# A change to a kernel

A Trainium2 kernel in raw Bass. Each change is traced through the code before it is run; then its result is given, and at the end why.

## The inputs

From the reference program:

~~~python
D_MODEL = 1024
BATCH = 1
SEQ = 1024
DEPTH = 1
DEC_BATCH = 8
DEC_SEQ = 4
PAST_LEN = 8192
PAGE_SIZE = 128
D_CONV = D_MODEL // 2
D_POOL = D_MODEL - D_CONV
D_MIX = D_CONV + D_POOL
CONV_WIDTH = 31
CONV_CTX = CONV_WIDTH - 1
CONV_HEADS = 8
POOL_WINDOWS = (2, 4, 8, 16)
N_POOL_GROUPS = len(POOL_WINDOWS)
POOL_GROUP = D_POOL // N_POOL_GROUPS
POOL_CTX = max(POOL_WINDOWS) - 1
N_MEM = 256
X_HEADS = 4
X_HEAD_DIM = D_MODEL // X_HEADS
D_FF = 4 * D_MODEL
LN_EPS = 1e-5
DN_ALPHA = (2.0 * DEPTH) ** 0.25
DN_BETA = (8.0 * DEPTH) ** -0.25
kernel_name = "hybrid_conv_pool_xattn_decoder_step"
_drawn_inputs = setup_inputs
def setup_inputs(seed: int = 0) -> dict:
    key = jax.random.key(seed)
    ks = iter(jax.random.split(key, 40))
    nrm = lambda shape, scale: jax.random.normal(next(ks), shape, jnp.float32) * scale
    d_in = 2 * D_CONV + D_POOL
    return {
        "x_prompt": nrm((BATCH, SEQ, D_MODEL), 1.0),
        "x_sample": nrm((DEC_BATCH, DEC_SEQ, D_MODEL), 1.0),
        "mem_prompt": nrm((BATCH, N_MEM, D_MODEL), 1.0),
        "cache_mem_k": nrm((DEPTH, DEC_BATCH, N_MEM, X_HEADS, X_HEAD_DIM), 1.0),
        "cache_mem_v": nrm((DEPTH, DEC_BATCH, N_MEM, X_HEADS, X_HEAD_DIM), DN_BETA),
        "state_conv": nrm((DEPTH, DEC_BATCH, CONV_CTX, D_CONV), 0.5),
        "state_pool": nrm((DEPTH, DEC_BATCH, POOL_CTX, D_POOL), 1.0),
        "w_in": nrm((DEPTH, D_MODEL, d_in), D_MODEL ** -0.5),
        "b_in": nrm((DEPTH, d_in), 0.02),
        "conv_w": nrm((DEPTH, CONV_WIDTH, D_CONV), CONV_WIDTH ** -0.5),
        "conv_b": nrm((DEPTH, D_CONV), 0.02),
        "gn_g": 1.0 + nrm((DEPTH, D_CONV), 0.02),
        "gn_b": nrm((DEPTH, D_CONV), 0.02),
        "pool_w": nrm((DEPTH, N_POOL_GROUPS, POOL_GROUP, POOL_GROUP), POOL_GROUP ** -0.5),
        "pool_scale": 1.0 + nrm((DEPTH, D_POOL), 0.1),
        "w_out": nrm((DEPTH, D_MIX, D_MODEL), D_MIX ** -0.5 * DN_BETA),
        "ln1_g": 1.0 + nrm((DEPTH, D_MODEL), 0.02),
        "ln1_b": nrm((DEPTH, D_MODEL), 0.02),
        "xq_w": nrm((DEPTH, D_MODEL, D_MODEL), D_MODEL ** -0.5),
        "xk_w": nrm((DEPTH, D_MODEL, D_MODEL), D_MODEL ** -0.5),
        "xv_w": nrm((DEPTH, D_MODEL, D_MODEL), D_MODEL ** -0.5 * DN_BETA),
        "xo_w": nrm((DEPTH, D_MODEL, D_MODEL), D_MODEL ** -0.5 * DN_BETA),
        "ln2_g": 1.0 + nrm((DEPTH, D_MODEL), 0.02),
        "ln2_b": nrm((DEPTH, D_MODEL), 0.02),
        "w1": nrm((DEPTH, D_MODEL, D_FF), D_MODEL ** -0.5),
        "b1": nrm((DEPTH, D_FF), 0.02),
        "w2": nrm((DEPTH, D_FF, D_MODEL), D_FF ** -0.5 * DN_BETA),
        "b2": nrm((DEPTH, D_MODEL), 0.02),
        "ln3_g": 1.0 + nrm((DEPTH, D_MODEL), 0.02),
        "ln3_b": nrm((DEPTH, D_MODEL), 0.02),
    }
def setup_inputs(seed=0):
    import zlib
    import numpy as np
    out = dict(_drawn_inputs(seed))
    spreads = {}
    factors = {'b_in': 2.689,
     'conv_b': 6.293,
     'gn_g': 21.4,
     'gn_b': 22.128,
     'ln1_g': 2.729,
     'ln1_b': 2.741,
     'ln2_g': 2.706,
     'ln2_b': 2.747,
     'b1': 4.62,
     'b2': 18.826,
     'ln3_g': 7.581,
     'ln3_b': 8.015,
     'pool_scale': 3.84}
    for name, (base, spread) in spreads.items():
        noise = np.random.default_rng([zlib.crc32(name.encode()), seed]).standard_normal(out[name].shape)
        drawn = base * np.exp(spread * noise) if base else spread * noise
        out[name] = __import__('jax').numpy.asarray(drawn.astype(out[name].dtype))
    for name, factor in factors.items():
        out[name] = (out[name] * factor).astype(out[name].dtype)
    return out
~~~

## The kernel

This version passes the check below. Parts that the changes do not touch are left out, as marked.

~~~python
from contextlib import ExitStack
import concourse.bass as bass
from concourse import mybir
P = 128
D = 1024
NB = D // P
TP = 1024
SB, ST = 8, 4
TS = SB * ST
T = TP + TS
D_CONV = 512
CB = D_CONV // P
# ... lines 13 to 16 left out
PCTX = 15
NMEM = 256
HEADS = 4
FF = 4096
# ... lines 21 to 30 left out
SLAB = NB * P
# ... lines 32 to 34 left out
DPEXT = ST + PCTX
BLK = 2 * T
S_IN, S_K, S_V, S_E1, S_E2, S_XQ, S_XO, S_FF = 0, 12, 20, 28, 32, 36, 44, 54
# ... lines 38 to 40 left out
NSLAB = S_FF + FFG * 2 * GB
GROWS = 3 * 2 * CB
# ... lines 43 to 49 left out
NPAR = _at
NCONST = 3 * P
# ... lines 52 to 57 stand in the diff
SCORE, TURNED, VALUES, DSCORE, DTURNED, DPICK = (6, 7, 0), (1, 4), (2, 5), 3, 5, 2
BY_CHUNK = {2: 0}
UP = FF // P
S_ST = S_FF + UP
GROUPS, UNITS = 6, 4
NU = GROUPS * UNITS
LAST = NSLAB - NB
# ... lines 65 to 72 stand in the diff
DEC_SLOT = [1 + n % 2 for n in range(8)] + [(n + 1) % 3 for n in range(8)]
def mapped(banks):
# ... lines 75 to 97 left out
def decoder_step(nc, hidden, xT, memT, slabs, pool_w, params, consts, conv_state, pool_state, dec_kv,
# ... lines 99 to 105 left out
    O_XH = BASE
    O_XL = O_XH + NB * T * 4
    O_Q = O_XL + NB * T * 4
    O_W = O_Q + NB * BLK * 4
    O_KV = O_W + 6 * SLAB * 4
# ... lines 111 to 114 left out
    def at(name, shape, dt, offset):
        return nc.alloc_sbuf_tensor_at(name, shape, dt, offset=offset)
    xh = at("x_high", [P, NB, T], f32r, O_XH)
    xl = at("x_low", [P, NB, T], f32r, O_XL)
    xf = at("x_full", [P, NB, T], f32, O_XL)
    q = at("mix", [P, NB, 2, T], f32r, O_Q)
    qf = at("mix_full", [P, NB, BLK], f32, O_Q)
# ... lines 122 to 148 left out
    sums = at("window_sums", [P, 2, T], f32, O_KV)
    acc = at("ffn_sum", [P, NB, T], f32, O_KV)
    relu = at("relu", [P, 2, T], f32, O_KV + NB * T * 4)
    s3 = at("ln3_scratch", [P, 4, T], f32, O_XH)
    par = at("params", [P, NPAR], f32, O_PAR)
    con = at("consts", [P, NCONST], f32, O_CON)
    out_high = at("w_out_high", [P, 2, SLAB], f32r, O_Q + CB * BLK * 4)
    out_low = at("w_out_low", [P, 2, SLAB], f32r, O_Q + CB * BLK * 4 + 2 * SLAB * 4)
# ... lines 157 to 161 left out
    forms_high = [at(f"form_high{i}", [P, 7, 2, HT], f32r, o) for i, o in enumerate((O_Q, O_XH))]
    forms_low = [at(f"form_low{i}", [P, 7, 2, HT], f32r, o + 14 * HT * 4) for i, o in enumerate((O_Q, O_XH))]
    forms_full = [at(f"form_full{i}", [P, 7, 2, HT], f32, o + 14 * HT * 4) for i, o in enumerate((O_Q, O_XH))]
# ... lines 165 to 171 stand in the diff
    inv128, inv64, ident = con[:, 0:P], con[:, P:2 * P], con[:, 2 * P:3 * P]
    def col(name, i=0, n=1):
# ... lines 174 to 176 left out
    ps = [banks[:, b, :] for b in range(8)]
    conv_sum = banks[:, 6:8, :].rearrange("p b n -> p (b n)")
    sems = {}
    def sem(name):
        if name not in sems:
            sems[name] = ctx.enter_context(nc.semaphore(name))
        return sems[name]
    full = [sem(f"bank_full{b}") for b in range(8)]
    free = [sem(f"bank_free{b}") for b in range(8)]
    split_done, used = sem("split_done"), sem("slab_used")
    class Own:
        def __init__(self, eng, name):
            self.eng, self.sem, self.n = eng, sem(name), 0
        def done(self, ins):
            ins.then_inc(self.sem, 1)
            self.n += 1
            return self.n
        def wait(self, n=None):
            self.eng.wait_ge(self.sem, self.n if n is None else n)
        def link(self, ins):
            self.done(ins)
            self.wait()
# ... lines 199 to 209 left out
    def slab_arrived(eng, stage, n, p, c, i, last=2):
        b = 3 * p + c
        if c == last:
# ... lines 213 to 216 left out
    def halves(w, p):
        return w[:, p, :].rearrange("p (a n) -> p a n", a=2)
# ... lines 219 to 231 stand in the diff
    def by_banks(ap):
        return ap.rearrange("p (b n) -> p b n", b=2)
    def form_order(i, G):
        by_dve = i in BY_DVE_FORMS
        order = BY_DVE_FORMS if by_dve else BY_POOL_FORMS
        return sem("form_low_dve" if by_dve else "form_low_pool"), len(order) * G + order.index(i) + 1
    ctx.enter_context(nc.allow_non_contiguous_dma(reason="the state's rows are short"))
    block = ctx.enter_context(nc.Block())
    @block.sync
    def _(sp):
        def load(n, p):
            sp.dma_start(raw[:, p, :], slabs[bass.ds(n, 1)].rearrange("a p n -> p (a n)")).then_inc(sem(f"raw_in{p}"), 16)
# ... lines 244 to 285 left out
        def load_next(n):
            sp.wait_ge(split_done, n - 1)
# ... lines 288 to 293 left out
        sp.wait_ge(full[VALUES[1]], FILLED["ATT"][VALUES[1]] + 8)
        load_dec(10, 0)
        for i in range(4):
            load_next(S_XO + 4 + i)
            load_dec(11 + i, 9 + i)
# ... lines 299 to 306 stand in the diff
                for p in range(2):
                    sp.wait_ge(sem(f"hidden_out{p}"), 32)
            elif G == 1:
                sp.wait_ge(used, S_ST)
                sp.wait_ge(sem("acc_set"), NB)
                for p in range(2):
                    sp.wait_ge(sem(f"hidden_out{p}"), 64)
            else:
                sp.wait_ge(sem("st_done"), 7 * UNITS * (G - 1))
            k = 4 * G
# ... lines 317 to 323 stand in the diff
                load_next(S_FF + 4 + j)
            hidden_out(j)
            if j == 9:
                forms_in(0)
        for U in range(NU):
            sp.wait_ge(sem("w_form_low"), 7 * U + 6)
            sp.wait_ge(sem("weight_sums"), 4 * (U + 1))
            load(S_ST + U + 2, U % 2)
            if U % UNITS == 0 and U // UNITS + 1 < GROUPS:
                forms_in(U // UNITS + 1)
            if U == NU - UNITS:
# ... lines 335 to 341 stand in the diff
            load(LAST + j, j % 2)
        for c, (a, z) in enumerate(CHUNKS[:2]):
            for h in range(2):
                sp.wait_ge(sem("x_norm"), NB * (6 + c) + 4 * (h + 1))
                f = slice(4 * h, 4 * h + 4)
                sp.dma_start(yT[:, f, a:z], acc[:, f, a:z]).then_inc(sem("y_out"), 16)
        a, z = CHUNKS[2]
        for k in range(4):
            f = slice(2 * k, 2 * k + 2)
            by_act, by_dve = (sum(j < 2 * k + 2 for j in done) for done in (BY_ACT, BY_DVE))
            sp.wait_ge(sem("y_by_act"), by_act)
            if by_dve:
                sp.wait_ge(sem("y_by_dve"), by_dve)
# ... lines 355 to 363 left out
    def _(pool):
        high_done = sem("high_done")
        own = Own(pool, "pool_own")
# ... lines 367 to 369 left out
        def split(n, p, turn, own=0, slots=(wh, wl), freed=None, at=None):
# ... lines 371 to 379 left out
        def splits(lo, hi):
            with pool.Fori(lo // 2, hi // 2) as i:
                for p in range(2):
                    split(2 * i + p, p, i, MEM_SLABS if lo >= S_E1 else 0)
# ... lines 384 to 526 left out
        pool.tensor_tensor(vl[:], vf[:], vh[:].bitcast(f32), ALU.subtract).then_inc(sem("kv_low"), 1)
# ... lines 528 to 530 left out
        pool.memset(inv64, 1.0 / D).then_inc(sem("inv_d_set"), 1)
        pool.tensor_scalar(minus128[:], inv128, -1.0, None, ALU.mult).then_inc(sem("minus_set"), 1)
        def out_split_low(n):
# ... lines 534 to 536 left out
            pool.tensor_tensor(low[:, slot, :], raw[:, slot, :], high[:, slot, :].bitcast(f32), ALU.subtract).then_inc(split_done, 1)
        def squares_added(c, lo, hi):
            a, z = CHUNKS[c]
# ... lines 540 to 546 stand in the diff
            for j in range(lo, hi):
                pool.wait_ge(sem("x_norm_high"), NB * (3 * (n - 1) + c) + j + 1)
                pool.tensor_tensor(xl[:, j, a:z], xf[:, j, a:z], xh[:, j, a:z].bitcast(f32), ALU.subtract)\
# ... lines 550 to 557 stand in the diff
        squares_added(2, 3, 5)
        ln_low(1, 0, 4)
        split(37, 1, 18, MEM_SLABS, freed=S_E2 + 2)
        squares_added(2, 5, 7)
        ln_low(1, 1)
        ln_low(1, 2)
        splits(38, 44)
        for c, (a, z) in enumerate(CHUNKS):
# ... lines 566 to 569 left out
            for b in range(2):
                ins = pool.tensor_tensor(xf[:, b, a:z], xh[:, b, a:z].bitcast(f32), xl[:, b, a:z].bitcast(f32), ALU.add)
# ... lines 572 to 612 left out
        split(S_FF + 2, 0, S_FF // 2 + 1, MEM_SLABS, freed=S_XO + 7)
        ln_low(2, 2)
        split(S_FF + 3, 1, S_FF // 2 + 1, MEM_SLABS, freed=S_XO + 8)
        def form_low(G, i):
            f = forms_full[G % 2][:, i]
            pool.wait_ge(sem("form_sums"), 4 * (G + 1))
            pool.wait_ge(sem("form_high"), 7 * G + FORM_HIGHS.index(i) + 1)
            pool.tensor_tensor(forms_low[G % 2][:, i], f, forms_high[G % 2][:, i].bitcast(f32), ALU.subtract)\
                .then_inc(sem("form_low_pool"), 1)
        def w_form_low(U, i):
            f = 7 * U + i
# ... lines 624 to 657 stand in the diff
        split(LATE + 1, 1, LAST // 2, MEM_SLABS, freed=S_ST)
        for j in range(2, NB):
            pool.wait_ge(sem("late_w_high"), j - 1)
# ... lines 661 to 670 stand in the diff
        for j in BY_POOL:
            pool.tensor_tensor(acc[:, j, a:z], acc[:, j, a:z], s3[:, 2, a:z], ALU.subtract).then_inc(sem("tail_centred"), 1)
        pool.wait_ge(sem("tail_rstd"), 1)
        for i, j in enumerate(BY_POOL):
            pool.wait_ge(sem("tail_centred"), i + 1)
            pool.tensor_tensor(acc[:, j, a:z], acc[:, j, a:z], s3[:, 0, a:z], ALU.mult).then_inc(sem("tail_scaled"), 1)
    @block.tensor
    def _(pe):
# ... lines 679 to 685 left out
        def slab_chunk(stage, p, c, i, parts, a, z, ready, signal, slots=(wh, wl)):
            b = 3 * p + c
            take(b, FREED[stage][b] + i)
            for k in range(NB):
# ... lines 690 to 693 left out
                last = product(ps[b][:, 0:z - a], slots[0][:, p, w], slots[1][:, p, w], high, low, k == 0, k == NB - 1)
# ... lines 695 to 728 left out
        with pe.Fori(0, 4) as i:
            for p in range(2):
                pe.wait_ge(sem("split_half"), 2 * i + p + 1)
                take(3 * p, FREED["K"][3 * p] + i)
                for k in range(NB):
# ... lines 734 to 736 left out
                    last = product(ps[3 * p][:, 0:NMEM], wh[:, p, w], wl[:, p, w], mem[:, 0, k], mem[:, 1, k], k == 0, k == 7)
# ... lines 738 to 752 left out
        for i in range(4):
            for p in range(2):
                pe.wait_ge(sem("split_half"), S_V - S_K + 2 * i + p + 1)
                for mt in range(2):
# ... lines 757 to 763 left out
                    for k in range(4):
# ... lines 765 to 767 left out
                        last = product(ps[b][:, o:o + 256], mem[:, 0, 4 * p + k, m], mem[:, 1, 4 * p + k, m],
# ... lines 769 to 773 left out
        def half_chunk(stage, p, turn, k0, m, c, ready=None, slots=(wh, wl), pivoted=False):
# ... lines 775 to 777 left out
            for k in range(4):
# ... lines 779 to 781 left out
                last = product(ps[b][:, 0:z - a], slots[0][:, p, w], slots[1][:, p, w], *q_parts(k0 + k, a, z), k == 0,
                               k == 3 and not pivoted)
            if pivoted:
                pe.wait_ge(sem("first_round"), c + 1)
                last = pe.matmul(ps[b][:, 0:z - a], minus128[:], first_round[:, a:z], start=False, stop=True)
            last.then_inc(used if b == 5 else full[b], 1)
        def half_slab(stage, n, p, turn, k0, blocks=(0, 1), ready=None):
# ... lines 789 to 798 left out
        def gn_variances(i):
# ... lines 800 to 802 left out
            for c, (a, z) in enumerate(CHUNKS):
                row = 2 * (CB * c + i)
                w = col("half", GROWS - 2 - row, GROWS)
                last = pe.matmul(ps[6][0:GROWS, 0:z - a], w, qf[:, i, T + a:T + z], start=(i == 0 and c == 0),
# ... lines 807 to 829 left out
        half_slab("E1D", S_E1 + 3, 1, 0, CB, blocks=(1,))
        def ln_stats(n, c):
            a, z = CHUNKS[c]
            src = s
            last_square = squares[:, NB - 1, a:z] if n == 1 else src[:, 3, a:z]
            pe.wait_ge(sem("inv_d_set"), 1)
            late = n == 2 and c == 2
# ... lines 837 to 860 stand in the diff
                    pe.wait_ge(split_done, S_E2 + turn + 1)
# ... lines 862 to 878 left out
        def scores(t):
            pe.wait_ge(sem("q_low"), CHUNK_OF[t] + 1)
            for h in range(HEADS):
# ... lines 882 to 886 left out
                for k in range(2):
                    f = 2 * h + k
                    tok = slice(t * P, (t + 1) * P)
                    last = product(ps[b][:, o:o + NMEM], q[:, f, 0, tok], q[:, f, 1, tok], kh[:, f, :], kl[:, f, :],
# ... lines 891 to 893 left out
        def prob_transposes(i, hh):
            for t in range(2):
# ... lines 896 to 898 left out
                for j in range(4):
                    m = (4 * hh + j) * P
                    last = pe.transpose(ps[b][:, j * P:(j + 1) * P], prob[:, t, m:m + P], ident)
                last.then_inc(full[b], 1)
        def values(i, hh):
            pe.wait_ge(sem("prob_t_low"), 2 * (2 * i + hh) + 2)
            for f in range(4):
# ... lines 906 to 908 left out
                for mt in range(2):
                    w = slice((4 * hh + f) * P, (4 * hh + f + 1) * P)
                    j = 2 * (f // 2) + mt
                    last = product(ps[b][:, (f % 2) * 2 * P:(f % 2 + 1) * 2 * P], vh[:, mt, w], vl[:, mt, w],
# ... lines 913 to 919 left out
        def dec_scores(n):
# ... lines 921 to 925 left out
            for f in range(2):
                for j in range(4):
                    last = pe.matmul(ps[DSCORE][32 * j:32 * j + 32, g * NMEM:(g + 1) * NMEM], qz[:, 2 * h + f, 4 * g + j, :],
# ... lines 929 to 1063 left out
        def unit_product(U, i):
# ... lines 1065 to 1067 left out
            pe.wait_ge(sem("w_form_low"), f + 1)
# ... lines 1069 to 1072 left out
            else:
                pe.wait_ge(sem("st_added"), f - 3)
            for c in range(2):
                out = ps[2 * k + c][:, 0:HT // 2]
                t = slice(c * HT // 2, (c + 1) * HT // 2)
                for kb in range(2):
                    w = slice(kb * P, (kb + 1) * P)
                    last = product(out, wh_forms[:, f % 8, w], wl_forms[:, f % 8, w], forms_high[b][:, i, kb, t],
                                   forms_low[b][:, i, kb, t], kb == 0, kb == 1)
            last.then_inc(sem("st_done"), 1)
        for U in range(NU):
# ... lines 1084 to 1093 stand in the diff
            high, low, slot = (wh, wl, j) if j < 2 else (late_high, late_low, j - 2)
            if c == 0:
                pe.wait_ge(split_done, LATE + j + 1)
            if c == 0 and j < 2:
                pe.wait_ge(sem("st_added"), 7 * NU - 3 + b // 2)
            take(b, FREED["W2"][b] + j // 2)
            for k in range(NB):
                if j == 0:
                    hidden_ready(c, k)
                w = slice(k * P, (k + 1) * P)
                last = product(ps[b][:, 0:z - a], high[:, slot, w], low[:, slot, w], *q_parts(k, a, z), k == 0, k == NB - 1)
            last.then_inc(used if c == 2 else full[b], 1)
        def pivot_3(c):
            a, z = CHUNKS[c]
# ... lines 1108 to 1114 stand in the diff
            a, z = CHUNKS[c]
# ... lines 1116 to 1129 stand in the diff
                if j == 1:
                    pivot_3(c)
# ... lines 1132 to 1134 left out
    @block.scalar
    def _(act):
        own = Own(act, "act_own")
        for i, (f, a, z) in enumerate(PIECES):
            act.wait_ge(sem(f"x_in{i}"), 16)
            act.copy(xh[:, f, a:z], xf[:, f, a:z]).then_inc(sem("x_high"), 1)
# ... lines 1141 to 1489 left out
        def form_high(G, *which):
            for i in which:
                if i in (0, 5, 6):
                    act.wait_ge(sem("forms_in"), 64 * (G + 1))
                else:
                    act.wait_ge(sem("form_sums"), 4 * G + {2: 1, 3: 2, 1: 3, 4: 4}[i])
                act.copy(forms_high[G % 2][:, i], forms_full[G % 2][:, i]).then_inc(sem("form_high"), 1)
        def w_form_high(U, i):
# ... lines 1498 to 1502 left out
            if i in (0, 4, 5):
                act.wait_ge(*unit_raw(U))
# ... lines 1505 to 1552 stand in the diff
        late_w_high(3)
# ... lines 1554 to 1567 left out
            affine(c - 1, 1)
# ... lines 1569 to 1575 stand in the diff
        act.wait_ge(sem("ln_var"), 9)
        act.copy(s3[:, 0, a:z], ps[5][:, 0:z - a]).then_inc(sem("tail_rstd"), 1)
        for j in BY_ACT:
# ... lines 1579 to 1582 left out
            act.activation(acc[:, j, a:z], acc[:, j, a:z], ACT.Identity, scale=col("ln3_g", j), bias=col("ln3_b", j))\
                .then_inc(sem("y_by_act"), 1)
    @block.vector
    def _(dve):
        own = Own(dve, "dve_own")
        stt, tt, ts = dve.scalar_tensor_tensor, dve.tensor_tensor, dve.tensor_scalar
# ... lines 1589 to 1762 left out
        def ln_1():
            variance, centre, invert, scale = norm_parts(1, s)
            def join(j, c):
# ... lines 1766 to 1771 left out
                tt(xf[:, j, a:z], xf[:, j, a:z], ps[b][:, 0:z - a], ALU.add).then_inc(free[b], 1)
                dve.wait_ge(free[b], FREED["E2"][b] + turn + 1)
                if j == 0:
                    b = 6 + c % 2
                    dve.wait_ge(full[b], FILLED["C1"][b] + c // 2 + 1)
                    tt(xf[:, 0, a:z], xf[:, 0, a:z], ps[b][:, 0:z - a], ALU.add).then_inc(sem("row_joined"), 1)
                else:
                    dve.sem_inc(sem("row_joined"), 1)
            def add(j, c):
                a, z = CHUNKS[c]
# ... lines 1782 to 1797 stand in the diff
            variance(0)
            centre(0, 0)
            blocks(1, 3, 4)
            invert(0)
            blocks(1, 4, 5)
            scale(0, 0)
            blocks(1, 5, 6)
            centre(0, 1)
            blocks(1, 6, 7)
# ... lines 1807 to 1988 left out
        def form_sums(G, *which):
            f = forms_full[G % 2]
            terms = {2: (3, 6, ALU.add), 3: (0, 3, ALU.subtract), 1: (2, 0, ALU.subtract), 4: (5, 1, ALU.subtract)}
            for i in which:
                x, y, op = terms[i]
                if i == 2:
                    dve.wait_ge(sem("forms_in"), 64 * (G + 1))
                else:
                    dve.wait_ge(sem("form_sums"), 4 * G + {3: 1, 1: 2, 4: 3}[i])
                tt(f[:, i], f[:, x], f[:, y], op).then_inc(sem("form_sums"), 1)
        def form_low(G, i):
            dve.wait_ge(sem("form_sums"), 4 * (G + 1))
# ... lines 2001 to 2020 stand in the diff
                      acc[:, u, 0:HT], acc[:, u, HT:T])[i]
            dve.wait_ge(sem("st_done"), 7 * U + i + 1)
            out, y = by_banks(target), pair(7 * U + i)
            if i in (0, 1, 3) and U < UNITS:
                dve.tensor_copy(out, y).then_inc(sem("st_added"), 1)
            else:
# ... lines 2027 to 2046 stand in the diff
                dve.wait_ge(free[3 * p + c], FREED["W1"][3 * p + c] + j // 2 + 1)
                tt(relu[:, p, a:z], relu[:, p, a:z], relu[:, p, a:z], ALU.mult).then_inc(sem("square"), 1)
            if j < NB:
                own.link(ts(acc[:, j, :], xh[:, j, :].bitcast(f32), ALPHA, col("b2", j), ALU.mult, ALU.add))
                ins = stt(acc[:, j, :], xl[:, j, :].bitcast(f32), ALPHA, acc[:, j, :], ALU.mult, ALU.add)
                if j >= UNITS:
# ... lines 2053 to 2083 stand in the diff
            if j == 0:
                dve.sem_inc(sem("ln3_first"), 1)
                return
            if j == 1:
                dve.wait_ge(full[6 + c % 2], FILLED["C3"][6 + c % 2] + c // 2 + 1)
# ... lines 2089 to 2104 stand in the diff
            variance(c - 1)
# ... lines 2106 to 2130 left out
def kernel(x_prompt, x_sample, mem_prompt, cache_mem_k, cache_mem_v, state_conv, state_pool,
# ... lines 2132 to 2140 left out
    def blocks(w, k=NB):
# ... lines 2142 to 2179 left out
    args, fed = {}, {}
    for name, a in arrays.items():
        fed[name + "_in"] = np.ascontiguousarray(a)
# ... lines 2183 to 2189 stand in the diff
    y = got["yT"].transpose(2, 1, 0).reshape(T, D)
    k = got["kT"].transpose(2, 1, 0).reshape(1, 1, NMEM, HEADS, D // HEADS)
# ... lines 2192 to 2197 left out
~~~

## The check

Each version is built for the chip and then run in the instruction-level simulator with its race detector on. The run must end, and the outputs must be finite and agree with the reference within bounds. A version can fail by a data race, a semaphore race, a deadlock, NaN or inf, wrong values, a read of memory that it has not written, or a refusal by the build. The simulator fills memory that was never written with NaN and refuses most reads of bytes that still belong to an earlier tile.

## Change 1, to the kernel above

~~~diff
--- before.py
+++ after.py
@@ -52,6 +52,8 @@
 CHUNK_OF = [0, 0, 0, 1, 1, 1, 2, 2]
 SIX = {b: 1 for b in range(6)}
 LN_MEAN = {6: 2, 7: 1}
+ROWS = (NB, NB, NB - 1)
+SUMMED = (0, 7, 14, 20)
 def times(n, banks):
     return {b: n * k for b, k in banks.items()}
 LINEAR = (times(4, SIX), (2, 5))
@@ -65,8 +67,9 @@
 LATE = LAST - NU
 HT = T // 2
 FORMS = ("11", "s2", "s1", "s3", "s4", "12", "22")
-FORM_HIGHS = (0, 5, 6, 2, 3, 1, 4)
-BY_DVE_FORMS, BY_POOL_FORMS = (2, 3, 1), (0, 5, 6, 4)
+FORM_HIGHS = (0, 2, 5, 6, 3, 1, 4)
+KEPT = UP - NB
+BY_DVE_FORMS, BY_POOL_FORMS = (2, 1, 3), (0, 4, 5, 6)
 BY_ACT, BY_DVE, BY_POOL = (0, 1, 2, 6, 7), (3, 4, 5), (6, 7)
 SECOND = (0, 1, 2, 3, 6, 7, 4, 5)
 SAMPLE_AT = (4, 6, 4, 0)
@@ -165,7 +168,9 @@
     sums_1 = at("product_1_sums", [P, UNITS, HT], f32, O_KV + NB * T * 4)
     sums_6 = at("product_6_sums", [P, UNITS, HT], f32, O_Q + 28 * HT * 4)
     sums_7 = at("product_7_sums", [P, UNITS, HT], f32, O_XH + 28 * HT * 4)
-    weight_sums = at("weight_sums", [P, 4, 256], f32, O_KV + NB * T * 4 + 2 * T * 4)
+    weight_sums = at("weight_sums", [P, 2, 3, 256], f32, O_KV + NB * T * 4 + 2 * T * 4)
+    relu_low = at("relu_low", [P, 2, T], f32r, O_KV + NB * T * 4)
+    unit_high = at("unit_high", [P, 2, T], f32r, O_Q + 28 * HT * 4)
     small = at("small", [P, 80], f32, O_SMALL)
     ones = at("ones", [P, 1], f32, O_SMALL + 320)
     poolw = qf[:, CB - 1, BLK - PB * P:BLK]
@@ -219,13 +224,17 @@
     wh_forms = wh[:].rearrange("p b (s n) -> p (b s) n", s=4)
     wl_forms = wl[:].rearrange("p b (s n) -> p (b s) n", s=4)
     def weight_source(U, i):
-        quarter = {0: 0, 4: 3, 5: 2}
+        quarter = {0: 0, 3: 1, 4: 3, 5: 2}
         if i in quarter:
             return raw[:, U % 2, quarter[i] * 256:(quarter[i] + 1) * 256]
-        return weight_sums[:, {2: 0, 1: 1, 3: 2, 6: 3}[i], :]
+        return weight_sums[:, U % 2, {2: 0, 1: 1, 6: 2}[i], :]
     def unit_raw(U):
         n = S_ST + U
         return sem(f"raw_in{U % 2}"), 16 * (n // 2 + 1 - MEM_SLABS // 4)
+    def units_out(j):
+        return 16 * (j // 2 + 1) + 16 * max(0, (j - KEPT) // 2 + 1)
+    def squared(j):
+        return 3 * j + max(0, j - KEPT)
     def pair(f):
         k = 2 * (f % 4)
         return banks[:, k:k + 2, 0:HT // 2]
@@ -299,8 +308,11 @@
         load_dec(15, 13)
         def hidden_out(j):
             p = j % 2
-            sp.wait_ge(sem("square"), 3 * (j + 1))
-            sp.dma_start(hidden[:, j, :], relu[:, p, :]).then_inc(sem(f"hidden_out{p}"), 16)
+            sp.wait_ge(sem("square"), squared(j + 1))
+            block = relu[:, p, :] if j < KEPT else relu_low[:, p, :].bitcast(f32)
+            sp.dma_start(hidden[:, j, :], block).then_inc(sem(f"hidden_out{p}"), 16)
+            if j >= KEPT:
+                sp.dma_start(hidden[:, j + NB, :], unit_high[:, p, :].bitcast(f32)).then_inc(sem(f"hidden_out{p}"), 16)
         def forms_in(G):
             b = G % 2
             if G == 0:
@@ -317,7 +329,8 @@
             for i, lo, t in ((6, k + 2, HT), (3, k, HT), (0, k, 0), (5, k + 2, 0)):
                 sp.dma_start(forms_full[b][:, i], hidden[:, lo:lo + 2, t:t + HT]).then_inc(sem("forms_in"), 16)
         def last_hidden_in(j):
-            sp.dma_start(qf[:, j, T:BLK], hidden[:, UP - NB + j, :]).then_inc(sem("forms_in"), 16)
+            for h, n in ((0, UP + j), (1, KEPT + j)):
+                sp.dma_start(q[:, j, h, :].bitcast(f32), hidden[:, n, :]).then_inc(sem("forms_in"), 16)
         loads(S_XO + 8, S_FF + 4)
         for j in range(UP):
             if j < UP - 2:
@@ -335,7 +348,7 @@
                 sp.wait_ge(sem("st_done"), 7 * (NU - UNITS))
                 for j in range(NB - 1):
                     last_hidden_in(j)
-        sp.wait_ge(sem("sums_joined"), 7 * UNITS - 4)
+        sp.wait_ge(sem("sums_joined"), 4 * UNITS)
         last_hidden_in(NB - 1)
         for j in range(2, NB):
             sp.wait_ge(split_done, LATE + j - 1)
@@ -540,7 +553,7 @@
             for j in range(lo, hi):
                 pool.wait_ge(sem("row_squared"), NB * c + j + 1)
                 if j > 1:
-                    pool.wait_ge(sem("row_added"), 6 * c + j - 1)
+                    pool.wait_ge(sem("row_added"), SUMMED[c] + j - 1)
                 pool.tensor_tensor(s[:, 1, a:z], s[:, 1, a:z], squares[:, j, a:z], ALU.add).then_inc(sem("row_added"), 1)
         def ln_low(n, c, lo=0, hi=NB):
             a, z = CHUNKS[c]
@@ -550,8 +563,8 @@
                     .then_inc(sem("x_norm_low"), 1)
         for n in range(S_E2 + 1, S_E2 + 4):
             out_split_low(n)
-        squares_added(0, 1, 7)
-        squares_added(1, 1, 7)
+        squares_added(0, 1, NB)
+        squares_added(1, 1, NB)
         ln_low(1, 0, 0, 4)
         squares_added(2, 1, 3)
         split(36, 0, 18, MEM_SLABS, freed=S_E2 + 1)
@@ -624,34 +637,21 @@
             pool.wait_ge(sem("w_form_high"), f + 1)
             pool.tensor_tensor(wl_forms[:, f % 8, :], weight_source(U, i), wh_forms[:, f % 8, :].bitcast(f32), ALU.subtract)\
                 .then_inc(sem("w_form_low"), 1)
-        def hidden_low(j):
-            pool.wait_ge(sem("form_high"), 7 * GROUPS + (j + 1))
-            pool.tensor_tensor(q[:, j, 1, :], qf[:, j, T:BLK], q[:, j, 0, :].bitcast(f32), ALU.subtract)\
-                .then_inc(sem("form_low_pool"), 1)
         splits(S_FF + 4, S_FF + 18)
         form_low(0, 0)
+        form_low(0, 4)
+        splits(S_FF + 18, S_FF + 20)
         form_low(0, 5)
-        splits(S_FF + 18, S_FF + 20)
         form_low(0, 6)
-        form_low(0, 4)
         splits(S_FF + 20, S_ST)
         for U in range(NU):
             G = U // UNITS
             for i in range(7):
                 w_form_low(U, i)
-                if U % UNITS == 3 and G + 1 < GROUPS:
-                    if i == 4:
-                        form_low(G + 1, 0)
-                    if i == 6:
-                        form_low(G + 1, 5)
-                if U % UNITS == 0 and G:
-                    if i == 1:
-                        form_low(G, 6)
-                    if i == 4:
-                        form_low(G, 4)
-                if U >= NU - 3 and i in (2, 5):
-                    hidden_low(2 * (U - NU + 3) + i // 5)
-        hidden_low(6)
+                if U % UNITS == 3 and G + 1 < GROUPS and i == 5:
+                    form_low(G + 1, 0)
+                if U % UNITS == 0 and G and i in (0, 3, 6):
+                    form_low(G, 4 + i // 3)
         pool.wait_ge(sem("st_done"), 7 * NU - 4)
         split(LATE, 0, LAST // 2, MEM_SLABS, freed=S_ST)
         pool.wait_ge(sem("st_done"), 7 * NU)
@@ -661,10 +661,10 @@
             pool.tensor_tensor(late_low[:, j - 2, :], raw[:, j % 2, :], late_high[:, j - 2, :].bitcast(f32), ALU.subtract)\
                 .then_inc(split_done, 1)
         for c, (a, z) in enumerate(CHUNKS):
-            for j in range(1, NB - 1):
+            for j in range(1, ROWS[c]):
                 pool.wait_ge(sem("row_squared"), 24 + (NB * c + j + 1))
                 if j > 1:
-                    pool.wait_ge(sem("row_added"), 18 + (6 * c + j - 1))
+                    pool.wait_ge(sem("row_added"), 20 + (SUMMED[c] + j - 1))
                 pool.tensor_tensor(s3[:, 1, a:z], s3[:, 1, a:z], s3[:, 2 + j % 2, a:z], ALU.add).then_inc(sem("row_added"), 1)
         a, z = CHUNKS[2]
         pool.wait_ge(sem("tail_mean"), 1)
@@ -837,24 +837,29 @@
             if late:
                 pe.wait_ge(sem("ln_d_late"), NB)
             elif n == 1:
-                pe.wait_ge(sem("row_summed"), 6 * (c + 1))
+                pe.wait_ge(sem("row_summed"), SUMMED[c + 1])
                 pe.wait_ge(sem("row_joined"), NB * (c + 1))
             else:
                 pe.wait_ge(sem("ln_d7"), BY_CHUNK[n] + c + 1)
             take(c, FREED[f"T{n}"][c])
-            pe.matmul(ps[c][:, 0:z - a], inv64, src[:, 0, a:z], start=True, stop=False)
-            pe.matmul(ps[c][:, 0:z - a], inv64, xf[:, SECOND[-1] if n == 2 and c == 2 else NB - 1, a:z], start=False, stop=True).then_inc(full[c], 1)
+            whole = n == 1 and c < 2
+            last = pe.matmul(ps[c][:, 0:z - a], inv64, src[:, 0, a:z], start=True, stop=whole)
+            if not whole:
+                last = pe.matmul(ps[c][:, 0:z - a], inv64, xf[:, SECOND[-1] if late else NB - 1, a:z], start=False, stop=True)
+            last.then_inc(full[c], 1)
             if late:
                 pe.wait_ge(sem("ln_sq_late"), NB)
                 pe.wait_ge(sem("ln_sq_late_used"), NB - 2)
             elif n == 1:
                 pe.wait_ge(sem("row_squared"), NB * (c + 1))
-                pe.wait_ge(sem("row_added"), 6 * (c + 1))
+                pe.wait_ge(sem("row_added"), SUMMED[c + 1])
             else:
                 pe.wait_ge(sem("ln_sq7"), BY_CHUNK[n] + c + 1)
             take(3 + c, FREED[f"T{n}"][3 + c])
-            pe.matmul(ps[3 + c][:, 0:z - a], inv64, src[:, 1, a:z], start=True, stop=False)
-            pe.matmul(ps[3 + c][:, 0:z - a], inv64, last_square, start=False, stop=True).then_inc(full[3 + c], 1)
+            last = pe.matmul(ps[3 + c][:, 0:z - a], inv64, src[:, 1, a:z], start=True, stop=whole)
+            if not whole:
+                last = pe.matmul(ps[3 + c][:, 0:z - a], inv64, last_square, start=False, stop=True)
+            last.then_inc(full[3 + c], 1)
         for c, (a, z) in enumerate(CHUNKS):
             for turn in range(4):
                 if c == 0:
@@ -1084,10 +1089,8 @@
             for i in range(7):
                 unit_product(U, i)
         def hidden_ready(c, k):
-            if c == 0 and k < NB - 1:
-                pe.wait_ge(sem("form_low_pool"), 4 * GROUPS + (k + 1))
-            elif c == 0:
-                pe.wait_ge(sem("form_low_dve"), 3 * GROUPS + (1))
+            if c == 0 and k in (0, NB - 1):
+                pe.wait_ge(sem("forms_in"), 64 * GROUPS + (32 * NB if k else 32 * (NB - 1)))
         def down_chunk(j, c):
             a, z = CHUNKS[c]
             b = 3 * (j % 2) + c
@@ -1108,7 +1111,7 @@
             b = 6 + c % 2
             pe.wait_ge(sem("ln3_first"), c + 1)
             if c:
-                pe.wait_ge(sem("row_summed"), 18 + (6 * c))
+                pe.wait_ge(sem("row_summed"), 20 + (SUMMED[c]))
             take(b, FREED["C3"][b] + c // 2)
             pe.matmul(ps[b][:, 0:z - a], inv128, acc[:, 0, a:z], start=True, stop=True).then_inc(full[b], 1)
         def stats_3(c):
@@ -1116,14 +1119,19 @@
             mean, var = ps[c][:, 0:z - a], ps[3 + c][:, 0:z - a]
             take(c, FREED["T3"][c])
             take(3 + c, FREED["T3"][3 + c])
-            pe.wait_ge(sem("row_summed"), 18 + (6 * (c + 1)))
-            pe.matmul(mean, inv64, s3[:, 0, a:z], start=True, stop=False)
-            pe.wait_ge(sem("row_added"), 18 + (6 * (c + 1)))
-            pe.matmul(var, inv64, s3[:, 1, a:z], start=True, stop=False)
+            whole = c < 2
+            pe.wait_ge(sem("row_summed"), 20 + (SUMMED[c + 1]))
+            means = pe.matmul(mean, inv64, s3[:, 0, a:z], start=True, stop=whole)
+            pe.wait_ge(sem("row_added"), 20 + (SUMMED[c + 1]))
+            variances = pe.matmul(var, inv64, s3[:, 1, a:z], start=True, stop=whole)
             pe.wait_ge(sem("row_joined"), 24 + (NB * (c + 1)))
-            pe.matmul(mean, inv64, acc[:, NB - 1, a:z], start=False, stop=True).then_inc(full[c], 1)
+            if not whole:
+                means = pe.matmul(mean, inv64, acc[:, NB - 1, a:z], start=False, stop=True)
+            means.then_inc(full[c], 1)
             pe.wait_ge(sem("row_squared"), 24 + (NB * (c + 1)))
-            pe.matmul(var, inv64, s3[:, 3, a:z], start=False, stop=True).then_inc(full[3 + c], 1)
+            if not whole:
+                variances = pe.matmul(var, inv64, s3[:, 3, a:z], start=False, stop=True)
+            variances.then_inc(full[3 + c], 1)
         for c in range(3):
             for j in range(NB):
                 down_chunk(j, c)
@@ -1505,48 +1513,38 @@
             else:
                 act.wait_ge(sem("weight_sums"), 4 * U + {2: 1, 3: 2, 1: 3, 6: 4}[i])
             act.copy(wh_forms[:, f % 8, :], weight_source(U, i)).then_inc(sem("w_form_high"), 1)
-        def hidden_high(*blocks):
-            for j in blocks:
-                act.wait_ge(sem("forms_in"), 64 * GROUPS + (112 if j < 7 else 128))
-                act.copy(q[:, j, 0, :], qf[:, j, T:BLK]).then_inc(sem("form_high"), 1)
         for j in range(UP):
             p = j % 2
             for c, (a, z) in enumerate(CHUNKS):
                 b = slab_arrived(act, "W1", S_FF + j, p, c, j // 2)
                 if c == 0 and j >= 2:
-                    act.wait_ge(sem(f"hidden_out{p}"), 16 * (j // 2))
+                    act.wait_ge(sem(f"hidden_out{p}"), units_out(j - 2))
                 act.activation(relu[:, p, a:z], ps[b][:, 0:z - a], ACT.Relu, bias=col("b1", j)).then_inc(free[b], 1)
             if j == 14:
                 form_high(0, *FORM_HIGHS)
+            if j >= KEPT:
+                act.wait_ge(sem("square"), squared(j) + 3)
+                act.copy(unit_high[:, p, :], relu[:, p, :]).then_inc(sem("unit_high"), 1)
         for U in range(NU):
             G = U // UNITS
             for i in range(7):
                 w_form_high(U, i)
-                if U % UNITS == 3 and G + 1 < GROUPS:
-                    if i == 1:
-                        form_high(G + 1, 0, 5, 6)
-                    if i == 3:
-                        form_high(G + 1, 2, 3)
-                    if i == 5:
-                        form_high(G + 1, 1, 4)
-                if U >= NU - 3 and i in (1, 4):
-                    hidden_high(2 * (U - NU + 3) + i // 4)
-                if U == NU - 1 and i == 5:
-                    hidden_high(6)
-        hidden_high(7)
+                turn = {(2, 0): 0, (2, 3): 2, (2, 5): 5, (2, 6): 6, (3, 0): 3, (3, 2): 1, (3, 4): 4}.get((U % UNITS, i))
+                if turn is not None and G + 1 < GROUPS:
+                    form_high(G + 1, turn)
         def late_w_high(j):
             n = LAST + j
             act.wait_ge(sem(f"raw_in{j % 2}"), 16 * (n // 2 + 1 - MEM_SLABS // 4))
             act.wait_ge(sem("st_done"), 7 * NU)
             if j >= 6:
-                act.wait_ge(sem("sums_joined"), 7 * UNITS)
+                act.wait_ge(sem("sums_joined"), 4 * UNITS)
             act.copy(late_high[:, j - 2, :], raw[:, j % 2, :]).then_inc(sem("late_w_high"), 1)
         def square_3(c, lo, hi):
             a, z = CHUNKS[c]
             for j in range(lo, hi):
                 act.wait_ge(sem("row_joined"), 24 + (NB * c + j + 1))
                 if j >= 3:
-                    act.wait_ge(sem("row_added"), 18 + (6 * c + j - 2))
+                    act.wait_ge(sem("row_added"), 20 + (SUMMED[c] + j - 2))
                 act.activation(s3[:, 2 + j % 2 if j else 1, a:z], acc[:, j, a:z], ACT.Square).then_inc(sem("row_squared"), 1)
         mean_square, std, affine = ln_parts(3, s3, acc)
         late_w_high(2)
@@ -1569,7 +1567,7 @@
         square_3(2, 7, NB)
         a, z = CHUNKS[2]
         mean_square(2)
-        act.wait_ge(sem("row_added"), 18 + (18))
+        act.wait_ge(sem("row_added"), 20 + (SUMMED[3]))
         act.copy(s3[:, 2, a:z], ps[2][:, 0:z - a]).then_inc(sem("tail_mean"), 1)
         std(2)
         act.wait_ge(sem("tail_inverted"), 1)
@@ -1782,16 +1780,16 @@
                 y = ps[6 + c % 2][:, 0:z - a]
                 dve.wait_ge(sem("row_joined"), NB * c + j + 1)
                 if j > 1:
-                    dve.wait_ge(sem("row_summed"), 6 * c + j - 1)
-                tt(y if j < 6 else s[:, 0, a:z], y if j > 1 else xf[:, 0, a:z], xf[:, j, a:z], ALU.add)\
+                    dve.wait_ge(sem("row_summed"), SUMMED[c] + j - 1)
+                tt(y if j < ROWS[c] - 1 else s[:, 0, a:z], y if j > 1 else xf[:, 0, a:z], xf[:, j, a:z], ALU.add)\
                     .then_inc(sem("row_summed"), 1)
-                if j == 6:
-                    dve.wait_ge(sem("row_summed"), 6 * (c + 1))
+                if j == ROWS[c] - 1:
+                    dve.wait_ge(sem("row_summed"), SUMMED[c + 1])
                     dve.sem_inc(free[6 + c % 2], 1)
             def blocks(c, lo, hi):
                 for j in range(lo, hi):
                     join(j, c)
-                    if 0 < j < 7:
+                    if 0 < j < ROWS[c]:
                         add(j, c)
             blocks(0, 0, NB)
             blocks(1, 0, 3)
@@ -2001,20 +1999,19 @@
             dve.wait_ge(sem("form_high"), 7 * G + FORM_HIGHS.index(i) + 1)
             tt(forms_low[G % 2][:, i], forms_full[G % 2][:, i], forms_high[G % 2][:, i].bitcast(f32), ALU.subtract)\
                 .then_inc(sem("form_low_dve"), 1)
-        def unit_weight_sums(U):
+        def unit_weight_sums(U, *which):
             b11, b12, b21, b22 = (raw[:, U % 2, k * 256:(k + 1) * 256] for k in range(4))
-            t1, t2, t3, t4 = (weight_sums[:, k, :] for k in range(4))
-            dve.wait_ge(*unit_raw(U))
-            if U:
-                dve.wait_ge(sem("w_form_low"), 7 * U)
-            else:
-                dve.wait_ge(sem("acc_set"), NB)
-            tt(t1, b12, b11, ALU.subtract).then_inc(sem("weight_sums"), 1)
-            tt(t3, b22, b12, ALU.subtract).then_inc(sem("weight_sums"), 1)
-            dve.wait_ge(sem("weight_sums"), 4 * U + 2)
-            tt(t2, t3, b11, ALU.add).then_inc(sem("weight_sums"), 1)
-            dve.wait_ge(sem("weight_sums"), 4 * U + 3)
-            tt(t4, b21, t2, ALU.subtract).then_inc(sem("weight_sums"), 1)
+            t1, t2, t4 = (weight_sums[:, U % 2, k, :] for k in range(3))
+            for k in which:
+                if k:
+                    dve.wait_ge(sem("weight_sums"), 4 * U + k)
+                else:
+                    dve.wait_ge(*unit_raw(U))
+                    if U > 1:
+                        dve.wait_ge(sem("w_form_low"), 7 * (U - 1))
+                out, x, y, op = ((t1, b12, b11, ALU.subtract), (b12, b22, b12, ALU.subtract), (t2, b12, b11, ALU.add),
+                                 (t4, b21, t2, ALU.subtract))[k]
+                tt(out, x, y, op).then_inc(sem("weight_sums"), 1)
         def add_product(U, i):
             u = U % UNITS
             target = (sums_1[:, u, :], sums_6[:, u, :], acc[:, 4 + u, HT:T], sums_7[:, u, :], acc[:, 4 + u, 0:HT],
@@ -2027,20 +2024,19 @@
                 tt(out, out, y, ALU.add).then_inc(sem("st_added"), 1)
         def join(u, i):
             first, sixth, seventh = sums_1[:, u, :], sums_6[:, u, :], sums_7[:, u, :]
-            c11, c12, c21, c22 = (acc[:, b, t] for b, t in ((u, slice(0, HT)), (4 + u, slice(0, HT)), (u, slice(HT, T)),
-                                                            (4 + u, slice(HT, T))))
-            sums = {2: ((sixth, first),), 3: ((seventh, sixth),), 4: ((c12, sixth), (c12, c22), (c22, seventh)),
-                    5: ((c11, first),), 6: ((c21, seventh),)}[i]
-            n = 7 * u + {2: 0, 3: 1, 4: 2, 5: 5, 6: 6}[i]
-            dve.wait_ge(sem("st_added"), 7 * (NU - UNITS + u) + i + 1)
-            for x, y in sums:
-                if n:
-                    dve.wait_ge(sem("sums_joined"), n)
-                tt(x, x, y, ALU.add).then_inc(sem("sums_joined"), 1)
-                n += 1
-        def hidden_low(j):
-            dve.wait_ge(sem("form_high"), 7 * GROUPS + (j + 1))
-            tt(q[:, j, 1, :], qf[:, j, T:BLK], q[:, j, 0, :].bitcast(f32), ALU.subtract).then_inc(sem("form_low_dve"), 1)
+            c11, c12 = acc[:, u, 0:HT], acc[:, 4 + u, 0:HT]
+            out, x, y = {1: (c11, c11, first), 2: (sixth, sixth, first), 3: (first, seventh, sixth), 4: (c12, c12, sixth)}[i]
+            dve.wait_ge(sem("st_added"), 7 * (NU - UNITS + u) + (i if i < 3 else i + 1))
+            if i > 1:
+                dve.wait_ge(sem("sums_joined"), 4 * u + i - 1)
+            tt(out, x, y, ALU.add).then_inc(sem("sums_joined"), 1)
+        def join_first(u):
+            dve.wait_ge(sem("st_added"), 7 * (NU - UNITS + u + 1))
+            dve.wait_ge(sem("sums_joined"), 4 * UNITS)
+            own.link(tt(acc[:, 4 + u, 0:HT], acc[:, 4 + u, 0:HT], acc[:, 4 + u, HT:T], ALU.add))
+        def join_last(u):
+            for b in (4 + u, u):
+                own.done(tt(acc[:, b, HT:T], acc[:, b, HT:T], sums_1[:, u, :], ALU.add))
         for j in range(UP):
             p = j % 2
             for c, (a, z) in enumerate(CHUNKS):
@@ -2053,31 +2049,39 @@
                     own.link(ins)
                     ins = tt(acc[:, j, 0:HT], acc[:, j, 0:HT], acc[:, j, HT:T], ALU.subtract)
                 ins.then_inc(sem("acc_set"), 1)
+            if j >= KEPT:
+                dve.wait_ge(sem("unit_high"), j - KEPT + 1)
+                tt(relu_low[:, p, :], relu[:, p, :], unit_high[:, p, :].bitcast(f32), ALU.subtract).then_inc(sem("square"), 1)
             if j == 13:
                 form_sums(0, 2, 3, 1, 4)
             if j in (16, 17, 18):
                 form_low(0, BY_DVE_FORMS[j - 16])
+        dve.wait_ge(sem("acc_set"), NB)
+        unit_weight_sums(0, 0, 1, 2, 3)
+        unit_weight_sums(1, 0, 1, 2, 3)
         for p in range(2):
-            dve.wait_ge(sem(f"hidden_out{p}"), 16 * UP // 2)
-        unit_weight_sums(0)
+            dve.wait_ge(sem(f"hidden_out{p}"), units_out(UP - 1))
         for U in range(NU):
             G, r = divmod(U, UNITS)
             for i in range(7):
                 add_product(U, i)
-                if i == 0 and U + 1 < NU:
-                    unit_weight_sums(U + 1)
+                if U + 2 < NU and i in (3, 4, 5):
+                    unit_weight_sums(U + 2, *((0, 1), (2,), (3,))[i - 3])
                 if G + 1 < GROUPS:
-                    if (r, i) in ((1, 2), (1, 4), (2, 1), (2, 3)):
-                        form_sums(G + 1, {(1, 2): 2, (1, 4): 3, (2, 1): 1, (2, 3): 4}[r, i])
-                    if r == 3 and i in (0, 2, 4):
-                        form_low(G + 1, BY_DVE_FORMS[i // 2])
-                elif i >= 2:
+                    turn = {(1, 1): 2, (1, 6): 3, (2, 1): 1, (2, 2): 4}.get((r, i))
+                    if turn is not None:
+                        form_sums(G + 1, turn)
+                    turn = {(2, 6): 2, (3, 1): 1, (3, 6): 3}.get((r, i))
+                    if turn is not None:
+                        form_low(G + 1, turn)
+                elif 1 <= i <= 4:
                     join(r, i)
-        hidden_low(7)
         variance, centre, invert, scale = norm_parts(3, s3, acc)
         def block_3(c, j):
             a, z = CHUNKS[c]
             pivot, total = ps[6 + c % 2][:, 0:z - a], ps[7 - c % 2][:, 0:z - a]
+            if c == 0 and j >= UNITS:
+                join_first(j - UNITS)
             b = slab_arrived(dve, "W2", LATE + j, j % 2, c, j // 2)
             tt(acc[:, j, a:z], acc[:, j, a:z], ps[b][:, 0:z - a], ALU.add).then_inc(free[b], 1)
             dve.wait_ge(free[b], FREED["W2"][b] + j // 2 + 1)
@@ -2089,16 +2093,19 @@
             for i in ((0, 1) if j == 1 else (j,)):
                 tt(acc[:, i, a:z], acc[:, i, a:z], pivot, ALU.subtract).then_inc(sem("row_joined"), 1)
             dve.wait_ge(sem("row_joined"), 24 + (NB * c + j + 1))
-            if j < 7:
+            if j < ROWS[c]:
                 if j > 1:
-                    dve.wait_ge(sem("row_summed"), 18 + (6 * c + j - 1))
-                tt(total if j < 6 else s3[:, 0, a:z], total if j > 1 else acc[:, 0, a:z], acc[:, j, a:z], ALU.add)\
+                    dve.wait_ge(sem("row_summed"), 20 + (SUMMED[c] + j - 1))
+                tt(total if j < ROWS[c] - 1 else s3[:, 0, a:z], total if j > 1 else acc[:, 0, a:z], acc[:, j, a:z], ALU.add)\
                     .then_inc(sem("row_summed"), 1)
-            else:
+            if j == NB - 1:
+                dve.wait_ge(sem("row_summed"), 20 + (SUMMED[c + 1]))
                 dve.sem_inc(free[6 + c % 2], 1)
         def blocks_3(c, lo, hi):
             for j in range(lo, hi):
                 block_3(c, j)
+                if c == 0 and j >= UNITS:
+                    join_last(j - UNITS)
         blocks_3(0, 0, NB)
         for c in (1, 2):
             blocks_3(c, 0, 3)
@@ -2183,7 +2190,7 @@
         args[name] = nc.dram_tensor(name + "_in", a.shape, mb.dt.float32, kind="ExternalInput").ap()
     for name, shape in outs.items():
         args[name] = nc.dram_tensor(name + "_res", shape, mb.dt.float32, kind="ExternalOutput").ap()
-    args["hidden"] = nc.dram_tensor("hidden", (P, UP, T), mb.dt.float32, kind="Internal").ap()
+    args["hidden"] = nc.dram_tensor("hidden", (P, UP + NB, T), mb.dt.float32, kind="Internal").ap()
     decoder_step(nc, **args)
     r = run(nc, [fed], core_ids=[0]).results[0]
     got = {name: np.asarray(r[name + "_res"]) for name in outs}
~~~

### Trace

1. The diff in order.
- Constants: `ROWS`, `SUMMED=(0,7,14,20)`, `KEPT=24`, new form orders.
- Buffers: `weight_sums` becomes two slots of three; `relu_low` overlays `relu`; `unit_high` overlays `sums_6`.
- Helpers: `weight_source` takes form 3 from raw quarter 1; `units_out` and `squared` count DMAs and squares.
- SP: `hidden_out` writes low and high for j>=24; `last_hidden_in` issues two DMAs on `forms_in`; the wait before block 7 is `sums_joined` 16.
- Pool: row counts, `hidden_low` removed, `form_low` moved.
- PE: LN matmuls with `whole`; `hidden_ready` waits on `forms_in`.
- ACT: `unit_high` copies, `hidden_high` removed, `form_high` moved.
- DVE: rows, `unit_weight_sums` two units ahead, `join` split into `join`, `join_first`, `join_last`.
- `hidden` grows to 40 blocks.

2. Are the row counts consistent? Chunks 0 and 1 add j=1..7, seven each; chunk 2 adds j=1..6. The totals are 7, 14, 20, which equal `SUMMED`, and the LN3 base moves from 18 to 20. `square_3` row j reuses slot `2 + j % 2` and waits for `20 + SUMMED[c] + j - 2`, the add of row j-2. The printed counts agree. The bodies of `mean_square`, `centre` and `norm_parts` are left out.

3. Does `whole` leave a bank without stop or increment? For c<2 one matmul has start=True and stop=True, and `means.then_inc(full[c], 1)` attaches to it. For c=2 the second matmul carries it. `pivot_3(1)` waits `row_summed` 27, so bank 7, the total of chunk 0, has been read. Closed.

4. Is the overlaying sound? T=1056 and HT=528. `unit_high` begins 28*528*4=59136 bytes into O_Q and takes 8448, ending at 67584, the end of the mix area. `relu_low` sits on `relu`, so the subtraction is in place. At j=24 ACT waits `square` >= 72+3=75, all three squares, then copies; DVE waits `unit_high` 1, then subtracts and brings `square` to 76=`squared(25)`, which SP awaits. `relu` for j=26 waits `units_out(24)`=16*13+16=224, so both DMAs of block 24 have landed before the area is rewritten. At the end `units_out(31)`=16*16+16*4=320 fits either parity, and DVE waits for it before any `sums_1` or `sums_6` write. Closed.

5. Weight sums: form 3 overwrites b12 in raw. `k=1` waits for `4 * U + 1`, so t1 has read b12; t2 waits for 2 and t4 for 3. ACT reads form 3 after `4*U+2`. The raw slot is reloaded after `w_form_low` 7U+6 and `weight_sums` 4(U+1). Slot U%2 of `weight_sums` is rewritten only after `w_form_low` 7(U-1), when unit U-2 is finished. The tile grows from 4096 to 6144 bytes, ending 48384 bytes past O_KV; the declaration of what follows is left out.

6. Form schedule: ACT does 0,2,5,6 in r=2 and 3,1,4 in r=3, equal to `FORM_HIGHS`. DVE makes sums 2 and 3 in r=1 and 1 and 4 in r=2, ahead of them. DVE's `form_low` order 2,1,3 and Pool's 0,4,5,6 match the two order tuples. DVE at (3,1) awaits form 1, which ACT reaches after `w_form_high(U,2)`, whose weight sums were made a unit or two earlier. No cycle shows.

7. Joins: at i=1 c11 gains product 1 before product 5 is added; the next `join` waits `sums_joined`, so the later read is ordered. At i=2..4 `sixth`, `first` and c12 follow the sums. `join_first` adds c22 to c12, and `join_last` adds `first` to c22 and c21; the old sums are reproduced. `sums_joined` 16 follows the last read of `sums_6`, so q[:,7], which begins at 59136, may then be filled.

8. Is the data that returns from `hidden` the right data? High goes to block j+8 (32..39) and is read at `UP + j`; low goes to j (24..31) and is read at `KEPT + j`. The forms use blocks 0..23 only. SP's `st_done` 140 implies that DVE passed its `hidden_out` waits, so the writes have landed. Closed.

9. Can the waits on `forms_in` be met by the wrong increments? Blocks 0..6 are issued at U=20, fourteen DMAs taking the count from 384 to 608. Block 7 is issued after `sums_joined` 16, two more, to 640. PE waits:
`pe.wait_ge(sem("forms_in"), 64 * GROUPS + (32 * NB if k else 32 * (NB - 1)))`
At k=0 that is 608, at k=7 it is 640. For 608 to mean that blocks 0..6 have landed, block 7 must not add anything until they have.

10. What would order them? Between U=20 and block 7 SP waits on `w_form_low`, `weight_sums` and `sums_joined`, none of which depends on those fourteen DMAs. The last `form_sums` and `form_high` waits, for G=5, ask only for 384. DVE's `join` uses the sums and `acc`, and PE's products for G=5 use the forms at O_XH; neither touches blocks 0..6 of q. So nothing before PE's own wait observes these transfers.

11. The removed lines did the ordering. Formerly `hidden_high(0)` waited 64*6+112 on ACT at U=21; later `w_form_high` calls on ACT fed U=23, whose products led to `sums_joined` and so to block 7. The old count was thus settled before block 7 was issued. `hidden_high` has gone, and its wait with it.

12. Does the shared SP queue order them? The Trainium skill's DMA page says that completion is not FIFO per issuing engine, and that two DMAs in flight on one semaphore let a later one's early increments fill the count. So 608 can be reached with up to 32 increments of block 7 in place of an earlier block's, and PE would read, for example, q[:,6] unlanded. The 640 wait is exact but comes only at k=7.

13. Other shared counters: `hidden_out{p}` partial waits are protected, since `relu` for j+2 awaits block j's landing. `raw_in{p}` reloads follow consumption. Only `forms_in` 608 is exposed.

14. Forecast: the arithmetic, aliasing and joins hold where printed. The one fault is the `forms_in` wait at 608, which two unordered sets of DMA increments can meet on any schedule the code allows. It should be reported as a semaphore race; the related data race on q follows from that same wait.

Verdict before the run: it fails with a semaphore race (chance of passing: 10 in 100).

### Result

The version passed the check. It also gave the right result on a Trainium2 chip.

## Why change 1 passed

A near version read memory that it had not written, or went out of bounds:

~~~text
RuntimeError: Attempt to read data for sbuf tensor mix_52 (id: 9) accessed memory that's potentially conflicting with
  - mix_full_53 (line 119, 
~~~

From that version to this one:

~~~diff
--- before.py
+++ after.py
@@ -170,4 +170,5 @@
     sums_7 = at("product_7_sums", [P, UNITS, HT], f32, O_XH + 28 * HT * 4)
     weight_sums = at("weight_sums", [P, 2, 3, 256], f32, O_KV + NB * T * 4 + 2 * T * 4)
+    relu_low = at("relu_low", [P, 2, T], f32r, O_KV + NB * T * 4)
     unit_high = at("unit_high", [P, 2, T], f32r, O_Q + 28 * HT * 4)
     small = at("small", [P, 80], f32, O_SMALL)
@@ -309,5 +310,6 @@
             p = j % 2
             sp.wait_ge(sem("square"), squared(j + 1))
-            sp.dma_start(hidden[:, j, :], relu[:, p, :]).then_inc(sem(f"hidden_out{p}"), 16)
+            block = relu[:, p, :] if j < KEPT else relu_low[:, p, :].bitcast(f32)
+            sp.dma_start(hidden[:, j, :], block).then_inc(sem(f"hidden_out{p}"), 16)
             if j >= KEPT:
                 sp.dma_start(hidden[:, j + NB, :], unit_high[:, p, :].bitcast(f32)).then_inc(sem(f"hidden_out{p}"), 16)
@@ -329,5 +331,5 @@
         def last_hidden_in(j):
             for h, n in ((0, UP + j), (1, KEPT + j)):
-                sp.dma_start(qf[:, j, h * T:h * T + T], hidden[:, n, :]).then_inc(sem("forms_in"), 16)
+                sp.dma_start(q[:, j, h, :].bitcast(f32), hidden[:, n, :]).then_inc(sem("forms_in"), 16)
         loads(S_XO + 8, S_FF + 4)
         for j in range(UP):
@@ -2050,5 +2052,5 @@
             if j >= KEPT:
                 dve.wait_ge(sem("unit_high"), j - KEPT + 1)
-                tt(relu[:, p, :], relu[:, p, :], unit_high[:, p, :].bitcast(f32), ALU.subtract).then_inc(sem("square"), 1)
+                tt(relu_low[:, p, :], relu[:, p, :], unit_high[:, p, :].bitcast(f32), ALU.subtract).then_inc(sem("square"), 1)
             if j == 13:
                 form_sums(0, 2, 3, 1, 4)
~~~

The place most easily broken is the new return path into `q`. The blocks come back by DMA and PE uses them as high and low parts, with no copy between. The near version wrote `qf[:, j, h * T:h * T + T]`. Its message says that a read of `mix_52` touched bytes potentially conflicting with `mix_full_53`, so the bytes stood under the overlaid name `qf`. The passing line writes `q[:, j, h, :].bitcast(f32)`, a view of the tensor that is read. The rule, from the message: for most reads, the simulator wants overlaid bytes written under the name that reads them. The message does not concern `relu_low`.

The 608 wait on `forms_in` also holds. At U=20 SP issues fourteen DMAs; at U=21 it issues `load(S_ST + U + 2, U % 2)`, the slab of unit 23. Unit 23's forms wait for that slab, its products feed `join(3, 4)`, and SP waits for `sums_joined` 16 before block 7. By the Trainium skill's DMA page a semaphore increment lands after every earlier write from that SDMA engine. All these transfers are issued from SP with 128 partitions, so k = 16. The slab's full count therefore follows the fourteen DMAs' data and increments, and block 7 cannot supply any of the 608. The simulator and chip runs passed; neither isolates this chain.

The trace in hindsight. Step 10 went wrong: "none of which depends on those fourteen DMAs". It looked for a direct consumer and missed the slab load of U=21, issued behind them on SP's row and required by `sums_joined` 16. Step 12 cited completion that is not FIFO, but not the same page's rule that the increment is strongly ordered on each engine; with k = 16 for both, every engine is covered. Up to 32 substitute increments was therefore false, as were step 13's "Only `forms_in` 608 is exposed" and the semaphore race of step 14. Step 11 treated the removed `hidden_high` wait as the only ordering.

Step 8 checked block numbers and landing, but not the name under which the bytes return. The removed `hidden_high` and `hidden_low` had written `q` itself; the printed `q[:, j, h, :].bitcast(f32)` beside the old `qf[:, j, T:BLK]` showed what replaced them.

To carry over. When a DMA replaces a compute copy into overlaid SBUF tensors, check that it writes under the name later read. Before calling a shared DMA count racy, look for a later transfer on the same queue, with k = 16 for both, whose full count gates the next increments.
